# Two transformer blocks with gated linear attention, recurrence, windowed attention and feed-forward

A Trainium2 kernel in Tile, and a series of changes to it. Each change is traced through the code, then its result is given.

The kernel runs two blocks over 1024 tokens in two halves of 512 columns, with the fp32 operands of `gemm_tok` and `product` split into a float32r high and low part and three matmuls per product. In `ffn_out` the 22 hidden slices are taken in the blocks of `FF_BLOCKS`: a "P" block multiplies plainly, and a "W" block forms each 2 × 2 group of outputs from seven products in Winograd's form. `forms` builds the seven operands from hidden slices, `supply` yields the seven operands from weights in the order in which `product` takes them, and `gather` adds the results from PSUM into the SBUF tiles `x[m][q]`. Side work such as `forms` and `residue` consists of generators in `self.bg`, of which the first advances by one step at each `self.tick()` and all are emptied by `self.drain()`. The framework records every access to a tile in program order and places the semaphore waits between engines and DMAs from that record.

## The inputs

The reference program's inputs, by name, type and shape:

~~~text
x: float32 [1, 1024, 1024]
c: float32 [1, 1024]
ctx: float32 [1, 256, 1024]
c_ctx: float32 [1024]
w_ada: float32 [1, 1024, 6144]
b_ada: float32 [1, 6144]
norm1_g: float32 [1, 1024]
w_in: float32 [1, 1024, 7200]
ln_v_g: float32 [1, 1024]
ln_v_b: float32 [1, 1024]
w_spatial: float32 [1, 8, 128, 128]
b_spatial: float32 [1, 8, 128]
w_alpha_f: float32 [1, 16, 512]
b_alpha_f: float32 [1, 512]
w_alpha_b: float32 [1, 16, 512]
b_alpha_b: float32 [1, 512]
gla_norm_g: float32 [1, 1024]
w_branch_a: float32 [1, 1024, 1024]
w_branch_b: float32 [1, 1024, 1024]
w_out: float32 [1, 1024, 1024]
norm2_g: float32 [1, 1024]
w_ffn_in: float32 [1, 1024, 5632]
w_ffn_out: float32 [1, 2816, 1024]
final_norm_g: float32 [1024]
norm_mix_g_2: float32 [1, 1024]
w_in_2: float32 [1, 1024, 5632]
b_gate_2: float32 [1, 2048]
conv_w_2: float32 [1, 4, 1024]
conv_b_2: float32 [1, 1024]
lru_lambda_2: float32 [1, 2, 1024]
lru_wa_2: float32 [1, 2, 16, 64, 64]
lru_ba_2: float32 [1, 2, 1024]
lru_wx_2: float32 [1, 2, 16, 64, 64]
lru_bx_2: float32 [1, 2, 1024]
attn_sink_2: float32 [1, 16]
w_out_2: float32 [1, 1024, 1024]
norm_ffn_g_2: float32 [1, 1024]
w_ffn_in_2: float32 [1, 1024, 5632]
w_ffn_out_2: float32 [1, 2816, 1024]
norm_final_g_2: float32 [1024]
~~~

## The kernel

This version passes the check below. Parts that the changes do not touch are left out, as marked.

~~~python
from collections import deque
from contextlib import ExitStack
import numpy as np
import concourse.bass as bass
import concourse.tile as tile
from concourse import mybir
from concourse.masks import make_identity
F32 = mybir.dt.float32
F32R = mybir.dt.float32r
I32 = mybir.dt.int32
AF = mybir.ActivationFunctionType
ALU = mybir.AluOpType
PSUM = bass.MemoryType.PSUM
P = 128
T = 1024
TC = 256
D = 1024
KT = D // P
FF = 2816
FT = FF // P
NH = 4
DK = 128
EPS = 1e-6
WINDOW = 128
FF_BLOCKS = (("P", 3), ("W", 6), ("P", 3), ("W", 6), ("P", 4))
LEAD = 5
ROWS = (6, 5)
WAITS = ((2, 2, 4), (2, 3, 8), (0, 0, 8))
HQ = 512
QS = (0, 1)
_VEC = [
# ... lines 32 to 37 left out
_VOFF = {}
# ... lines 39 to 42 left out
NV = _n
def hs(q):
    return slice(q * HQ, q * HQ + HQ)
class Prog:
# ... lines 47 to 56 left out
    def pool(self, ctx, name, bufs, **k):
        if k.get("space") != bass.MemoryType.DRAM:
            k["reuse_waits"] = "tile"
        return ctx.enter_context(self.tc.tile_pool(name=name, bufs=bufs, **k))
    def banks(self, ctx, mm, ax, tag):
        self.pm = self.pool(ctx, "pm" + tag, mm, space=PSUM)
        self.pa = self.pool(ctx, "pa" + tag, ax, space=PSUM)
    def mm_bank(self):
        return self.pm.tile([P, HQ], F32, name="mm")
    def ax_bank(self):
        return self.pa.tile([P, HQ], F32, name="ax")
# ... lines 68 to 78 left out
    def slot(self, *dims, dt=F32):
        return self.shaped(self.sp.tile([P, T], dt, name="slot"), dims)
    def slots_of(self, n, *dims, dt=F32):
        return [self.slot(*dims, dt=dt) for _ in range(n)]
    def t512(self, dt=F32):
        return self.tmp.tile([P, HQ], dt, name="t512")
    def half(self, dt=F32):
        return self.gp.tile([P, HQ], dt, name="half")
    def part(self, dt=F32R):
        return self.hp.tile([P, HQ], dt, name="hl")
    def hnew(self, n=8):
        hi, lo = [[None, None] for _ in range(n)], [[None, None] for _ in range(n)]
        for q in QS:
            for k in range(n):
                hi[k][q] = self.hp.tile([P, HQ], F32R, name="hl")
                lo[k][q] = self.hp.tile([P, HQ], F32R, name="hl")
        return hi, lo
    def gnew(self, n, dt):
        return [[self.half(dt), self.half(dt)] for _ in range(n)]
    def vec(self, name, i=0):
        o, w = _VOFF[name]
        return self.vt[:, o + i:o + i + 1]
    def vecs(self, name):
        o, w = _VOFF[name]
        return self.vt[:, o:o + w]
    def dram(self, name, shape, dt=F32):
        return self.dr.tile(shape, dt, name=name)
    def unit(self, src, kt=8, width=P, eng=None, raw=None, into=None):
        nc = self.nc
        self.loads += 1
        self.flush(False)
        n = kt * width
        v = lambda t: t[:, :n].rearrange("p (k c) -> p k c", c=width)
        r = v(self.raw.tile([P, 1024], F32, name="raw") if raw is None else raw)
        if src is not None:
            nc.sync.dma_start(r, src.rearrange("p (k c) -> p k c", c=width))
        hi, lo = (v(t) for t in into or [self.wp.tile([P, 1024], F32R, name=nm) for nm in ("wh", "wl")])
        nc.scalar.copy(hi, r)
        self.last_split = (eng or nc.gpsimd).tensor_tensor(lo, r, hi.bitcast(F32), op=ALU.subtract).ins
        return hi, lo
    def wide(self, src, eng=None, raws=(None, None)):
        return [self.unit(src[i], kt=4, width=256, eng=eng if i else None, raw=raws[i]) for i in range(2)]
    def gemm(self, o, w, h, l, q, kt=8, s=slice(None), mid=None):
# ... lines 122 to 129 left out
    def gemm_tok(self, o, ws, h, l, t):
        mm = self.nc.tensor.matmul
        q, s = t // 4, slice((t % 4) * P, (t % 4 + 1) * P)
        for k in range(8):
            wh, wl = ws[k // 4]
            mm(o, h[k][q][:, s], wh[:, k % 4], start=k == 0, stop=False)
            mm(o, l[k][q][:, s], wh[:, k % 4], start=False, stop=False)
            mm(o, h[k][q][:, s], wl[:, k % 4], start=False, stop=k == 7)
    def proj(self, src, fn, mid=None):
        w = []
        def chunk(q):
            if not q:
                w.append(self.unit(src))
            ps = self.mm_bank()
            self.gemm(ps, w[0], self.h, self.l, q, mid=mid)
            fn(ps, q)
        return [lambda q=q: chunk(q) for q in QS]
    def split(self, hi, lo, x, eng=None):
        self.nc.scalar.copy(hi, x)
        (eng or self.nc.vector).tensor_tensor(lo, x, hi.bitcast(F32), op=ALU.subtract)
    def tick(self, n=1):
        for _ in range(n):
            while self.bg:
                try:
                    next(self.bg[0])
                    break
                except StopIteration:
                    self.bg.popleft()
    def drain(self, together=False):
        while self.bg:
            self.tick()
            if together:
                self.bg.rotate(-1)
    def store(self, dst, src):
        self.lag.append((self.loads + 2, dst, src))
    def flush(self, every=True):
        while self.lag and (every or self.lag[0][0] <= self.loads):
            _, dst, src = self.lag.popleft()
            self.nc.sync.dma_start(dst, src)
    def step(self, chunks, n=1):
        for c in chunks:
            c()
            self.tick(n)
    def square_into(self, acc, src, first, scale=1.0, eng=None):
        nc = self.nc
        dst = acc if first else self.t512()[:, :src.shape[-1]]
        self.last_square = nc.scalar.activation(dst, src, AF.Square, scale=scale).ins
        if not first:
            (eng or nc.gpsimd).tensor_tensor(acc, acc, dst, op=ALU.add)
    def squares(self, acc, src, eng):
        for i, s in enumerate(src):
            self.square_into(acc, s, i == 0, eng=eng)
        return acc
    def token_sums(self, accs, ps, o):
        nb = accs[0].shape[-1] // P
        for b in range(nb):
            for i, a in enumerate(accs):
                self.nc.tensor.matmul(ps[:, o + b:o + b + 1], a[:, b * P:b * P + P], self.ones[:, 0:1],
                                      start=i == 0, stop=i == len(accs) - 1)
    def rsqrt(self, x):
        V = self.nc.vector
        n = x.shape[-1]
        y, t = self.sm.tile([P, 8], F32, name="rsy")[:, :n], self.sm.tile([P, 8], F32, name="rst")[:, :n]
# ... lines 193 to 200 left out
    def spread(self, r):
        nb = r.shape[-1]
        ps = self.ax_bank()[:, :nb * P]
        for b in range(nb):
            self.nc.tensor.transpose(ps[:, b * P:b * P + P], r[:, b:b + 1].to_broadcast([P, P]), self.ident)
        return ps
    def rstd(self, accs, n=D):
# ... lines 208 to 211 left out
        ms = self.sm.tile([P, 8], F32, name="ms")[:, :nb]
# ... lines 213 to 216 left out
    def now(self, steps):
        while True:
            try:
                next(steps)
            except StopIteration as e:
                return e.value
# ... lines 223 to 232 left out
    def norm(self, q, acc, A, B=None):
        nc = self.nc
        V = nc.vector
# ... lines 236 to 240 left out
        def normed(k, h):
            x = self.x[k][q]
            V.scalar_tensor_tensor(h, x, A(k), rs, op0=ALU.mult, op1=ALU.mult)
            if B is not None:
                nc.scalar.activation(h, h, AF.Identity, bias=B(k))
            return h
        def parts(n, k, src, eng):
            new = self.half if n in ("T1", "T3", "T4") else self.part
            self.X[n][k] = hi, lo = new(F32R), new(F32R)
            self.split(hi, lo, src, eng=eng)
# ... lines 251 to 270 left out
    def constants(self):
        nc, cst = self.nc, self.cst
        self.vt = cst.tile([P, NV], F32, name="vt")
        nc.sync.dma_start(self.vt, self.I["vec"])
        self.ident = cst.tile([P, P], F32, name="ident")
        make_identity(nc, self.ident)
        self.ones = cst.tile([P, P], F32, name="ones")
        nc.vector.memset(self.ones, 1.0)
        self.sink = cst.tile([P, 16], F32, name="sinks")
        nc.sync.dma_start(self.sink, self.I["sink"].partition_broadcast(P))
    def ada_first(self):
        nc, cst = self.nc, self.cst
        V = nc.vector
        self.A1, self.B1 = (cst.tile([P, 8, 2], F32, name=n) for n in ("A1", "B1"))
        self.mod = cst.tile([P, 32], F32, name="mod")
# ... lines 286 to 288 left out
        pick = cst.tile([P, 3], F32, name="pick")
# ... lines 290 to 293 left out
        for s in QS:
# ... lines 295 to 319 left out
            A, B = self.A1[:, js], self.B1[:, js]
# ... lines 321 to 325 left out
    def ada_one(self, m):
        nc = self.nc
        self.ada_sum()
        r = self.raw.tile([P, 1024], F32, name="raw")
        nc.sync.dma_start(r, self.I["w_ada"][m])
        a = self.ap.tile([P, P], F32, name="ada")
# ... lines 332 to 335 left out
    def ada_sum(self):
        if self.ada_part:
            nc = self.nc
            m, a = self.ada_part
            ps = self.ax_bank()[:, :1]
            nc.tensor.matmul(ps, a, self.ones[:, 0:1], start=True, stop=True)
            nc.vector.tensor_scalar(self.mod[:, m:m + 1], ps, self.vec("b_ada", 16 + m), None, op0=ALU.add)
            self.ada_part = None
    def ada_last(self):
        V = self.nc.vector
        self.ada_sum()
        self.A2 = self.cst.tile([P, 8], F32, name="A2")
        V.tensor_scalar(self.A2, self.mod[:, 16:24], 1.0, None, op0=ALU.add)
        V.tensor_tensor(self.A2, self.A2, self.vecs("norm2_g"), op=ALU.mult)
        self.g1h = self.cst.tile([P, 8], F32, name="g1h")
        V.tensor_scalar(self.g1h, self.mod[:, 0:8], 0.5, None, op0=ALU.mult)
    def start(self):
        nc, I = self.nc, self.I
        self.sc = self.cst.tile([P, 8, 2], F32, name="sc")
# ... lines 355 to 369 left out
        def modulated(ks):
            for k in ks:
                self.modulated(ct[k], rc, self.A1[:, k, 1:2], self.B1[:, k, 1:2], self.hc[k][0], self.lc[k][0],
                               eng=nc.gpsimd if k in (1, 3) else None)
# ... lines 374 to 388 left out
    def first_weights(self):
        nc, I = self.nc, self.I
        r = self.raw.tile([P, 1024], F32, name="raw")
# ... lines 392 to 404 left out
    def load_latents(self, q):
        for k in range(0, 8, 2):
            t = self.slot(2, HQ)
            self.nc.sync.dma_start(t, self.I["xT"][k:k + 2, :, hs(q)].rearrange("k p t -> p k t"))
            self.x0[q].extend([t[:, 0], t[:, 1]])
# ... lines 410 to 453 left out
    def low_rank(self, waf, st, h, l, n, q):
        nc = self.nc
        w = min(HQ, n)
        ps = self.mm_bank()[:96, :w]
        self.gemm(ps, waf, h, l, q)
        so = st[:, q * HQ:q * HQ + w]
        nc.scalar.copy(so, ps)
        nc.vector.tensor_tensor(so[32:64], ps[32:64], so[32:64].bitcast(F32), op=ALU.subtract)
# ... lines 462 to 475 left out
    def latent_decays(self, stl, zs):
        for d in QS:
            out = yield from self.decays(stl, T, zs, d)
            for h, b in enumerate(out):
                self.store(self.bdr[d, h], b)
            yield
# ... lines 482 to 484 left out
        def values(h):
            return self.wide(I["w_vv"][h], eng=nc.vector, raws=(self.slot(), self.slot()))
# ... lines 487 to 509 left out
    def context_states(self, st, zs):
        nc = self.nc
        self.Si = self.slots_of(2, NH, 256)
        for d in QS:
# ... lines 514 to 526 left out
            for h in range(NH):
# ... lines 528 to 531 left out
                S = self.Si[d][:, h]
# ... lines 533 to 536 left out
    def ends(self, c, d):
        nc = self.nc
        end = 0 if d else 63
        tot = c[:, :, end:end + 1]
        et = self.sm.tile([P, 16], F32, name="et")
        es = self.sm.tile([P, 8], F32, name="es")
        nc.scalar.activation(et, tot.rearrange("p a o -> p (a o)"), AF.Exp, scale=1 / 16)
        e2 = et.rearrange("p (s o) -> p s o", o=2)
        nc.vector.tensor_tensor(es, e2[:, :, 0], e2[:, :, 1], op=ALU.mult)
        return tot, e2, es
# ... lines 547 to 555 left out
    def gla_consts(self):
# ... lines 557 to 559 left out
        for d in QS:
            nc.gpsimd.memset(self.zm[d], 0.0)
            m = self.mkp.tile([P, P], I32, name=f"mk{d}")
# ... lines 563 to 567 left out
        self.ghalf = self.cst.tile([P, 8], F32, name="ghalf")
        nc.vector.tensor_scalar(self.ghalf, self.vecs("gla_norm_g"), 0.5, None, op0=ALU.mult)
    def gla_proj(self, h, B):
        nc, I = self.nc, self.I
        out = []
        for nm, scale in (("q", DK ** -0.5), ("k", 1.0)):
            def evac(ps, q, nm=nm, scale=scale):
                if not q:
                    B[nm] = self.slot()
                nc.scalar.activation(B[nm][:, hs(q)], ps, AF.Copy, scale=scale)
# ... lines 578 to 605 left out
    def gla_dir(self, h, d, B, X):
# ... lines 607 to 629 left out
        S = [x for t in self.slots_of(2, 4, 256) for x in (t[:, i] for i in range(4))]
# ... lines 631 to 666 left out
    def gla_head(self, h, B):
        nc = self.nc
        X = self.gla_decayed(h, 0, B)
        yield
        yield
        for d in QS:
            steps = self.gla_dir(h, d, B, X)
            next(steps)
            if not d:
                X = self.gla_decayed(h, 1, B)
# ... lines 677 to 710 left out
    def gate_unit(self, nm, m, dst):
        nc = self.nc
        def evac(ps, q):
            s = self.t512()
            nc.scalar.activation(s, ps, AF.Tanh, scale=0.5)
            nc.scalar.dma_start(dst[m][:, hs(q)], s)
        return self.proj(self.I[nm][m], evac)
    def phase_a(self):
        with ExitStack() as ctx:
# ... lines 720 to 724 left out
            def take(n):
                r = gates[:n]
                del gates[:n]
                return r
# ... lines 729 to 733 left out
            B = [{} for _ in range(NH + 1)]
# ... lines 735 to 753 left out
    def load_heads(self, parts):
        self.flush()
        for k in range(6):
            r = self.slot()
            self.nc.sync.dma_start(r, self.bout[k])
            for q in QS:
                self.split(parts[0][k][q], parts[1][k][q], r[:, hs(q)], eng=self.nc.gpsimd if k % 2 else None)
            yield
# ... lines 762 to 773 left out
    def spatial(self):
        nc, I = self.nc, self.I
        V = nc.vector
        v = [[self.half().rearrange("p (n c) -> p n c", c=P) for _ in QS] for _ in range(8)]
        stats = self.cst.tile([P, 8, 8, 6], F32, name="lnst")
# ... lines 779 to 793 left out
        mv = self.cst.tile([P, 8, 2], F32, name="lnmv")
        for n in range(8):
            V.bn_aggr(mv[:, n], stats[:, n])
        ms = self.sm.tile([P, 8], F32, name="ms")
# ... lines 798 to 810 left out
        for g in range(8):
# ... lines 812 to 818 left out
            def u_evac(ps, q):
                u = self.t512()
                nc.scalar.activation(u, ps, AF.Gelu)
                px = self.ax_bank()
                for i in range(4):
                    nc.tensor.matmul(px[:, i * P:i * P + P], v[g][q][:, i], ws[g // 4][:, g % 4], start=True, stop=True)
                t = self.t512()
                V.scalar_tensor_tensor(t.rearrange("p (a b) -> p a b", b=P), px.rearrange("p (a b) -> p a b", b=P),
                                       self.vec("ln_v_g", g), cb[g // 4][:, g % 4:g % 4 + 1].to_broadcast([P, 4, P]),
# ... lines 828 to 833 left out
    def merge1(self, ah, al):
        nc, I = self.nc, self.I
        h, l = self.hnew()
        for m in range(8):
            w = self.unit(I["w_ba"][m])
            for q in QS:
                sg, yb = self.t512(), self.t512()
                nc.sync.dma_start(sg, self.sga[m][:, hs(q)])
                nc.sync.dma_start(yb, self.ybd[m][:, hs(q)])
                ps = self.mm_bank()
                self.gemm(ps, w, ah, al, q)
# ... lines 845 to 849 left out
        self.residual(I["xT"], I["w_o"], h, l, lambda m: self.g1h[:, m:m + 1], lambda q, acc: self.norm(
            q, acc, lambda k: self.A2[:, k:k + 1], lambda k: self.mod[:, 8 + k:9 + k]))
    def residual(self, src, wo, h, l, scale, norm):
        nc = self.nc
        x = self.x = [[None, None] for _ in range(8)]
        self.xs = self.dram(f"xs{self.loads}", [8, P, T])
        for q in QS:
            for k in range(8):
                x[k][q] = self.half()
                nc.sync.dma_start(x[k][q], src[k][:, hs(q)])
        for q in QS:
            acc = self.half()
            for m in range(8):
                w = self.unit(wo[m])
                ps = self.mm_bank()
                self.gemm(ps, w, h, l, q)
                self.tick()
                nc.vector.scalar_tensor_tensor(x[m][q], ps, scale(m), x[m][q], op0=ALU.mult, op1=ALU.add)
                self.square_into(acc, x[m][q], m == 0, eng=nc.vector if m > 5 else None)
                nc.scalar.dma_start(self.xs[m][:, hs(q)], x[m][q])
            self.bg.append(norm(q, acc))
    def ffn_in(self, wi, hid):
        nc = self.nc
        V = nc.vector
        add, sub = ALU.add, ALU.subtract
        nf = FT
        def load(f, i, j):
            r = self.half()
            nc.sync.dma_start(r, wi[2 * f + i][:, hs(j)])
            return r
        def total(a, b, op):
            s = self.half()
            V.tensor_tensor(s, a, b, op=op)
            return s
        def parts(*srcs):
            hi, lo = (self.wp.tile([P, 1024], F32R, name=nm) for nm in ("wh", "wl"))
            out = []
            for i, s in enumerate(srcs):
                h, l = hi[:, hs(i)], lo[:, hs(i)]
                self.split(h, l, s, eng=nc.gpsimd)
                out.append([t.rearrange("p (k c) -> p k c", c=P) for t in (h, l)])
            return out
        banks = [0]
        def product(w, n):
            mm = nc.tensor.matmul
            self.tick()
            banks[0] += 1
            o = self.mm_bank() if banks[0] % 2 else self.ax_bank()
            wh, wl = w
            for k, (h, l) in enumerate(self.X[n]):
                mm(o, wh[:, k], h, start=k == 0, stop=False)
                mm(o, wh[:, k], l, start=False, stop=False)
                mm(o, wl[:, k], h, start=False, stop=k == 3)
            return o
        def copied(a):
            t = self.half()
            nc.scalar.copy(t, a)
            return t
        def gate(a):
            s = self.t512()
            nc.scalar.activation(s, a, AF.Silu)
            return s
        def hidden(f, q, s, c):
            V.tensor_tensor(s, s, c, op=ALU.mult)
            self.store(hid[f][:, hs(q)], s)
        raws, todo, ready = {}, [], deque()
        seen = [0]
        def ahead(f):
            self.loads += 1
            self.flush(False)
            for g in (f, f + 1):
                if g < nf and g not in raws and (g == f or f >= LEAD - 1):
                    raws[g] = [load(g, i, j) for i in QS for j in QS]
            a11, a12, a21, a22 = raws.pop(f)
            s1 = total(a21, a22, add)
            s2 = total(s1, a11, sub)
            s3 = total(a11, a21, sub)
            s4 = total(a12, s2, sub)
            todo.extend([s2, s1, s3, a22, s4] if f < LEAD else [a11, s2, s1, s3, a22, a12, s4])
        def fill():
            while len(ready) < 7 and (todo or seen[0] < nf):
                while len(todo) < 2 and seen[0] < nf:
                    ahead(seen[0])
                    seen[0] += 1
                ready.extend(parts(*todo[:2]))
                del todo[:2]
        def weights():
            fill()
            return ready.popleft()
        first = []
        for f, (w1, w2) in enumerate([parts(load(f, 0, 0), load(f, 0, 1)) for f in range(LEAD)]):
            t = copied(product(w1, "B11"))
            s = total(t, product(w2, "B21"), add)
            nc.scalar.activation(s, s, AF.Silu)
            first.append((t, s))
            if not f:
                ahead(0)
                seen[0] = 1
        for f in range(nf):
            if f < LEAD:
                t, s0 = first[f]
            else:
                t = copied(product(weights(), "B11"))
            u2 = total(t, product(weights(), "T2"), add)
            p5 = product(weights(), "T1")
            u3 = total(u2, product(weights(), "T3"), add)
            c22 = total(u3, p5, add)
            V.tensor_tensor(u2, u2, p5, op=add)
            V.tensor_tensor(u3, u3, product(weights(), "T4"), op=sub)
            if f >= LEAD:
                V.tensor_tensor(t, t, product(weights(), "B21"), op=add)
                s0 = gate(t)
            hidden(f, 0, s0, u3)
            V.tensor_tensor(u2, u2, product(weights(), "B22"), op=add)
            hidden(f, 1, gate(u2), c22)
    def ffn_out(self, wo, hid, xs, scale, pieces, squares, norm, extra=lambda: iter(())):
        nc = self.nc
        V = nc.vector
        add, sub = ALU.add, ALU.subtract
        x = self.x = [[None, None] for _ in range(8)]
        full = slice(0, HQ)
        starts = [sum(n for _, n in FF_BLOCKS[:i]) for i in range(len(FF_BLOCKS))]
        def plain(f0, n, H):
            i = 0
            for q in QS:
                for f in range(n):
                    t = self.half()
                    nc.sync.dma_start(t, hid[f0 + f][:, hs(q)])
                    H[0][f][q], H[1][f][q] = hi, lo = self.half(F32R), self.half(F32R)
                    self.split(hi, lo, t, eng=nc.gpsimd if i % 2 else None)
                    i += 1
                    yield
        def forms(f0, n, X):
            n //= 2
            for nm in ("B11", "B21", "T1", "T2", "T3", "T4", "B22"):
                X[nm] = []
                for k in range(n):
                    new = self.half if nm == "B11" or nm == "B21" and k < n - 1 else self.part
                    X[nm].append((new(F32R), new(F32R)))
            def load(k):
                B = []
                for f in (k, n + k):
                    for q in QS:
                        B.append(self.t512() if k % 2 else self.half())
                        nc.sync.dma_start(B[-1], hid[f0 + f][:, hs(q)])
                return B
            B = [load(k) for k in range(min(n, 2))]
            yield
            for k in range(n):
                b11, b12, b21, b22 = B.pop(0)
                parts = lambda nm, t, eng=None: self.split(*X[nm][k], t, eng=eng)
                parts("B11", b11)
                parts("B22", b22, nc.gpsimd)
                yield
                V.tensor_tensor(b11, b12, b11, op=sub)
                nc.gpsimd.tensor_tensor(b12, b22, b12, op=sub)
                parts("T1", b11)
                V.tensor_tensor(b22, b22, b11, op=sub)
                yield
                parts("B21", b21)
                parts("T2", b22)
                yield
                V.tensor_tensor(b21, b21, b22, op=sub)
                parts("T3", b12, nc.gpsimd)
                parts("T4", b21)
                if k + 2 < n:
                    B.append(load(k + 2))
                yield
        def block(bi):
            kind, n = FF_BLOCKS[bi]
            H = {} if kind == "W" else ([[None, None] for _ in range(n)], [[None, None] for _ in range(n)])
            return H, (forms if kind == "W" else plain)(starts[bi], n, H)
        space = []
        def room(w):
            if not space:
                hi, lo = (self.wp.tile([P, 1024], F32R, name=nm) for nm in ("wh", "wl"))
                space.extend((hi[:, hs(i)][:, :w], lo[:, hs(i)][:, :w]) for i in QS)
            return space.pop(0)
        def supply():
            for bi, ((kind, n), f0) in enumerate(zip(FF_BLOCKS, starts)):
                cols = slice(f0 * P, (f0 + n) * P)
                if bi == len(FF_BLOCKS) - 1:
                    kept = []
                    for m in range(8):
                        with self.tc.issue_after(self.last_square):
                            kept.append(self.unit(wo[m][:, cols], kt=n, into=[self.part(), self.part()]))
                        yield kept[m], 2
                    for _ in pieces[1:]:
                        for w in kept:
                            yield w, 2
                    return
                if kind == "P":
                    space.clear()
                    for m in range(8):
                        yield self.unit(wo[m][:, cols], kt=n), 2
                    continue
                w = n // 2 * P
                held = None
                for p in range(4):
                    self.loads += 1
                    self.flush(False)
                    raw = [self.raw.tile([P, 1024], F32, name="raw") for _ in QS]
                    for i in QS:
                        nc.sync.dma_start(raw[i][:, :n * P], wo[2 * p + i][:, cols])
                    (a11, a12), (a21, a22) = ((r[:, :w], r[:, w:2 * w]) for r in raw)
                    def done(src):
                        hi, lo = room(w)
                        self.split(hi, lo, src, eng=nc.gpsimd)
                        return [t.rearrange("p (k c) -> p k c", c=P) for t in (hi, lo)], 1
                    yield done(a11)
                    s1 = self.t512()[:, :w]
                    V.tensor_tensor(s1, a21, a22, op=add)
                    yield done(s1)
                    if held:
                        yield held
                    h12 = done(a12)
                    V.tensor_tensor(a21, a11, a21, op=sub)
                    V.tensor_tensor(a11, s1, a11, op=sub)
                    V.tensor_tensor(a12, a12, a11, op=sub)
                    yield done(a11)
                    yield done(a12)
                    if p < 3:
                        yield h12
                        yield done(a21)
                        held = done(a22)
                    else:
                        yield done(a21)
                        yield h12
                        yield done(a22)
        source, ready = supply(), deque()
        def weights():
            while sum(n for _, n in ready) < 7:
                w = next(source, None)
                if w is None:
                    break
                ready.append(w)
            return ready.popleft()[0]
        banks = [0]
        def bank():
            banks[0] += 1
            return self.mm_bank() if banks[0] % 2 else self.ax_bank()
        def product(xs, onto=None):
            mm = nc.tensor.matmul
            wh, wl = weights()
            o = bank() if onto is None else onto
            go = {} if onto is None else {"skip_group_check": True}
            for k, (h, l) in enumerate(xs):
                mm(o, wh[:, k], h, start=k == 0 and onto is None, stop=False, **go)
                mm(o, wh[:, k], l, start=False, stop=False, **go)
                mm(o, wl[:, k], h, start=False, stop=k == len(xs) - 1, **go)
            self.tick()
            return o
        def gather(m, q, s, po, eng=V):
            xx = x[m][q][:, s]
            if scale is None:
                eng.tensor_tensor(xx, po, xx, op=add)
            else:
                V.scalar_tensor_tensor(xx, po, scale(m), xx, op0=ALU.mult, op1=add)
        def residue():
            was = None
            for m, q in [(m, q) for m in range(8) for q in QS] + [(None, None)]:
                if was:
                    V.tensor_tensor(was[0], was[0], was[1], op=add)
                if m is not None:
                    was = x[m][q], self.half()
                    nc.sync.dma_start(was[1], xs[m][:, hs(q)])
                    yield
        nxt = block(0)
        self.now(nxt[1])
        self.flush()
        for bi, (kind, nb) in enumerate(FF_BLOCKS[:-1]):
            H = nxt[0]
            nxt = block(bi + 1)
            if bi == 3:
                self.bg.append(residue())
            self.bg.append(nxt[1])
            if bi == 1:
                self.bg.append(extra())
            if kind == "P":
                for m in range(8):
                    w = weights()
                    for q in QS:
                        po = bank()
                        self.gemm(po, w, *H, q, kt=nb)
                        self.tick()
                        if bi:
                            gather(m, q, full, po)
                        else:
                            x[m][q] = self.half()
                            nc.scalar.activation(x[m][q], po, AF.Copy, scale=1.0 if scale is None else scale(m))
            else:
                last = None
                def ends():
                    m, u = last
                    gather(m + 1, 0, full, product(H["T4"], u))
                for m in range(0, 8, 2):
                    u = product(H["B11"])
                    gather(m, 0, full, u)
                    v = product(H["T1"])
                    t = self.t512()
                    nc.scalar.activation(t, v, AF.Copy, scale=1.0 if scale is None else scale(m + 1))
                    nc.gpsimd.tensor_tensor(x[m + 1][1], x[m + 1][1], t, op=add)
                    if last:
                        ends()
                    product(H["T2"], u)
                    gather(m, 1, full, u)
                    product(H["B22"], v)
                    gather(m, 1, full, v)
                    if m < 6:
                        gather(m, 0, full, product(H["B21"]))
                    product(H["T3"], u)
                    gather(m + 1, 1, full, u)
                    if m == 6:
                        gather(m, 0, full, product(H["B21"]))
                    last = m, u
                ends()
            self.drain()
        nb = FF_BLOCKS[-1][1]
        self.turn = []
        for q, s in pieces:
            accs = [self.half()[:, :s.stop - s.start] for _ in squares]
            for m in range(8):
                w = weights()
                po = bank()[:, :s.stop - s.start]
                self.gemm(po, w, *nxt[0], q, kt=nb, s=s)
                self.tick()
                gather(m, q, s, po)
                for a, sc in zip(accs, squares):
                    self.square_into(a, x[m][q][:, s], m == 0, scale=sc(m), eng=V if a is accs[0] and s == full or not q or m > 5 else None)
                if (q, m) in ((0, 7), (1, 4)):
                    self.turn.append(self.last_square)
            self.bg.append(norm(q, s, accs))
    def ffn(self, wi, wo, *a):
        hid = self.dram(f"hid{self.loads}", [FT, P, T])
        self.ffn_in(wi, hid)
        self.ffn_out(wo, hid, self.xs, *a)
    def block1(self):
        with ExitStack() as ctx:
# ... lines 1188 to 1195 left out
            gg = self.cst.tile([P, 8], F32, name="gg")
# ... lines 1197 to 1203 left out
    def between(self, q, accs, gg):
        nc = self.nc
        V = nc.vector
        x = self.x
        if not q:
            self.h, self.l = ([[None, None] for _ in range(8)] for _ in QS)
        yield
# ... lines 1211 to 1213 left out
        ms = self.sm.tile([P, 8], F32, name="ms")
# ... lines 1215 to 1220 left out
        yield
        if not q:
            yield
        b2, b1 = self.spread(rr), self.spread(r1)
        for k in range(8):
            self.h[k][q], self.l[k][q] = hi, lo = self.part(), self.part()
            t = self.t512()
            V.scalar_tensor_tensor(t, x[k][q], gg[:, k:k + 1], b2, op0=ALU.mult, op1=ALU.mult)
            self.split(hi, lo, t, eng=nc.gpsimd if k % 4 else None)
# ... lines 1230 to 1235 left out
    def lru_consts(self):
        nc, cst = self.nc, self.cst
        e, z, z2, s, m = (self.sm.tile([P, 16], F32, name=f"lc{i}", bufs=1) for i in range(5))
        lam = self.vecs("lru_lambda_2")
        nc.scalar.activation(e, lam, AF.Abs)
        nc.scalar.activation(e, e, AF.Exp, scale=-1.0)
        nc.vector.tensor_scalar(z, e, 2.0, None, op0=ALU.add)
        nc.vector.reciprocal(z, z)
# ... lines 1244 to 1252 left out
        self.c8, self.n8, self.hba, self.hbx, self.hbz = (cst.tile([P, 16], F32, name=f"lk{i}") for i in range(5))
        for dst, src, f in ((self.c8, s, -4.0), (self.n8, s, 4.0), (self.hba, self.vecs("lru_ba_2"), 0.5),
                            (self.hbx, self.vecs("lru_bx_2"), 0.5), (self.hbz, self.vecs("b_gate_2"), 0.5)):
            nc.vector.tensor_scalar(dst, src, f, None, op0=ALU.mult)
    def lru_front(self, j, F):
        nc = self.nc
        V = nc.vector
        def evac(ps, q):
            if not q:
                F["u"] = self.slot()
            u = F["u"]
            nc.scalar.copy(u[:, hs(q)], ps)
            if not q:
                return
            uc = F["uc"] = self.slot()
# ... lines 1268 to 1275 left out
    def lru_gates(self, j, F):
        nc = self.nc
        def chunk(d):
            if not d:
                F["w"] = self.unit(self.I["w2_lru"][j], kt=4)
            wh, wl = F["w"]
            i = 8 * d + j
            F["t", d], F["i", d] = self.slots_of(2)
            for t, dst, bias in ((0, F["t", d], self.hba), (1, F["i", d], self.hbx)):
                w = (wh[:, 2 * d + t:2 * d + t + 1], wl[:, 2 * d + t:2 * d + t + 1])
                for q in QS:
                    ps = self.ax_bank()
                    self.gemm(ps, w, *F["c"], q, kt=1)
                    nc.scalar.activation(dst[:, hs(q)], ps, AF.Tanh, bias=bias[:, i:i + 1], scale=0.5)
        return [lambda d=d: chunk(d) for d in QS]
    def lru_rest(self, j, F):
        nc = self.nc
        V = nc.vector
        def decay(d):
            i = 8 * d + j
            c8, n8 = self.c8[:, i:i + 1], self.n8[:, i:i + 1]
            tr = F["t", d]
            a = F["a", d] = self.slot()
            nc.scalar.activation(a, tr, AF.Exp, bias=c8, scale=c8)
            nc.scalar.activation(tr, tr, AF.Tanh, bias=n8, scale=n8)
            V.scalar_tensor_tensor(F["i", d], F["i", d], 1.0, F["uc"], op0=ALU.add, op1=ALU.mult)
        def rate(d):
            for q in QS:
                b, tr = self.t512(), F["t", d][:, hs(q)]
                nc.scalar.activation(b, F["a", d][:, hs(q)], AF.Square)
                V.scalar_tensor_tensor(b, tr, 0.0, b, op0=ALU.max, op1=ALU.mult)
                V.scalar_tensor_tensor(tr, tr, 0.0, b, op0=ALU.max, op1=ALU.add)
        def root(d):
            nc.scalar.activation(F["t", d], F["t", d], AF.Sqrt, scale=0.25)
        def scan(d):
            a, b, o = F["a", d], F["t", d], F["i", d]
            V.tensor_tensor(b, b, o, op=ALU.mult)
            if d:
                V.tensor_tensor_scan(o[:, ::-1], a[:, ::-1], b[:, ::-1], 0.0, op0=ALU.mult, op1=ALU.add)
                nc.gpsimd.tensor_tensor(F["i", 0], F["i", 0], F["i", 1], op=ALU.add)
            else:
                V.tensor_tensor_scan(o, a, b, 0.0, op0=ALU.mult, op1=ALU.add)
        return [lambda: decay(0), lambda: (rate(0), decay(1)), lambda: rate(1), lambda: (root(0), root(1)),
                lambda: (scan(0), scan(1))]
    def attention_consts(self):
        nc, cst = self.nc, self.cst
        it, dist, mk = (t[:, :384] for t in (self.t512(), self.half(), self.half()))
        it = it.bitcast(I32)
        nc.gpsimd.iota(it, pattern=[[-1, 384]], base=P, channel_multiplier=1)
# ... lines 1325 to 1328 left out
        for i in range(16):
            t = self.half()[:, :384]
            nc.vector.scalar_tensor_tensor(t, dist, -2.0 ** (-0.5 * (i + 1)), mk, op0=ALU.mult, op1=ALU.add)
            yield
            nc.sync.dma_start(self.abias[i // 2][:, i % 2], t)
    def keys_values(self):
        nc, I = self.nc, self.I
# ... lines 1336 to 1339 left out
        for q in QS:
            for t in (4 * q, 4 * q + 2):
# ... lines 1342 to 1344 left out
                self.tick()
                b = self.t512()
                nc.scalar.copy(b, ps)
                nc.scalar.dma_start(self.vd[:, t:t + 2], b.rearrange("p (s c) -> p s c", c=256))
            for u in range(2):
                if not q:
                    with self.tc.issue_after(self.turn[1]):
                        wk.append(self.unit(I["w2_k"][u]))
                ps = self.mm_bank()
                self.gemm(ps, wk[u], self.h, self.l, q)
                self.tick()
                b = self.t512()
                nc.scalar.copy(b, ps)
                for e in QS:
                    nc.scalar.dma_start(self.kd[2 * u + e][:, hs(q)], b[64 * e:64 * e + 64])
    def att_group(self, G):
        nc = self.nc
        kh, kl = (self.kq.tile([P, T], F32R, name="kq") for _ in QS)
# ... lines 1363 to 1369 left out
        vhl = self.vp.tile([P, T], F32R, name="vhl").rearrange("p (n c) -> p n c", c=P)
        self.split(vhl[:, :, 0:64], vhl[:, :, 64:128], b)
        return kh, kl, vhl
    def att_pair(self, j, F):
        nc = self.nc
        def evac(ps, q):
            if not q:
                F["q"] = [self.kq.tile([P, T], F32R, name="kq") for _ in QS]
            for e in QS:
                a, b = slice(64 * e, 64 * e + 64), slice(64 - 64 * e, 128 - 64 * e)
                t = F["q"][e][:, hs(q)]
                nc.scalar.activation(t[a], ps[a], AF.Copy, scale=0.125)
                nc.vector.scalar_tensor_tensor(t[b], ps[a], 0.125, t[a].bitcast(F32), op0=ALU.mult, op1=ALU.subtract)
        return self.proj(self.I["w2_q"][j], evac, self.tick)
    def att_scores(self, j, n, K, Q):
        nc = self.nc
        V = nc.vector
# ... lines 1387 to 1390 left out
        p = self.pp.tile([P, 2, 384], F32, name="p")[:, :, :w]
        st = self.sm.tile([P, 8], F32, name="ast")
        mx, nm, dn, es = (st[:, 2 * i:2 * i + 2] for i in range(4))
        sk = self.sink[:, 2 * j:2 * j + 2]
        for e in QS:
            ps = self.pc.tile([P, HQ], F32, name="sc")[:, :w]
# ... lines 1397 to 1410 left out
    def att_turned(self, n, p):
        nc = self.nc
        nb = p.shape[-1] // P
        tt = self.pp.tile([P, 2, 2, 3 * P], F32R, name="pt")
        for e in QS:
            pt = self.pc.tile([P, HQ], F32, name="sc")[:, :nb * P]
# ... lines 1417 to 1420 left out
    def att_values(self, n, K, X, o):
# ... lines 1422 to 1425 left out
        po = self.po.tile([P, 256], F32, name="po")
# ... lines 1427 to 1430 left out
        t = self.pp.tile([P, 2, P], F32, name="ot", bufs=1)
# ... lines 1432 to 1434 left out
    def attention(self, j, K, F):
        bias = self.pp.tile([P, 2, 384], F32, name="bias", bufs=1)
        self.nc.sync.dma_start(bias, self.abias[j])
        Q = F["q"], bias
# ... lines 1439 to 1441 left out
        for n in range(8):
# ... lines 1443 to 1446 left out
            X = self.att_turned(n, p)
# ... lines 1448 to 1450 left out
    def gates(self, j, F):
        nc, I = self.nc, self.I
        V = nc.vector
        held = []
        def g_evac(ps, q):
            held.append(ps)
            if q:
                F["g"] = self.slot()
                for i in QS:
                    nc.scalar.activation(F["g"][:, hs(i)], held[i], AF.Gelu_apprx_tanh)
        def za_evac(ps, q):
            t, h, g = self.t512(), F["i", 0][:, hs(q)], F["g"][:, hs(q)]
            nc.scalar.activation(t, ps, AF.Tanh, bias=self.hbz[:, j:j + 1], scale=0.5)
            V.scalar_tensor_tensor(g, t, 1.0, g, op0=ALU.add, op1=ALU.mult)
            nc.gpsimd.tensor_tensor(h, h, g, op=ALU.mult)
        def zb_evac(ps, q):
            if not q:
                F["z"] = self.slot()
            nc.scalar.activation(F["z"][:, hs(q)], ps, AF.Tanh, bias=self.hbz[:, 8 + j:9 + j], scale=0.5)
        return self.proj(I["w2_g"][j], g_evac, self.tick) + self.proj(I["w2_z"][j], za_evac, self.tick) + self.proj(I["w2_z"][8 + j], zb_evac, self.tick)
    def merged(self, j, F):
        nc = self.nc
        for q in QS:
            o, z, h = (F[k][:, hs(q)] for k in ("o", "z", ("i", 0)))
            nc.vector.scalar_tensor_tensor(o, z, 1.0, o, op0=ALU.add, op1=ALU.mult)
            nc.gpsimd.tensor_tensor(o, o, h, op=ALU.add)
            self.store(self.mgd[j][:, hs(q)], o)
    def mixers(self):
        with ExitStack() as ctx:
# ... lines 1480 to 1487 left out
            F = [{} for _ in range(9)]
            def front(j):
                return self.lru_front(j, F[j]) + self.att_pair(j, F[j]) + self.lru_gates(j, F[j])
            K = self.att_group(0)
            self.step(front(0))
            rest = self.lru_rest(0, F[0])
            for j in range(8):
                if j and j % 2 == 0:
                    K = self.att_group(j // 2)
# ... lines 1497 to 1553 left out
    def run(self):
        with ExitStack() as ctx:
            self.constants()
            self.block1()
            self.block2()
def _units(w):
    k, m = w.shape
    return w.reshape(k // 128, 128, m // 128, 128).transpose(2, 1, 0, 3).reshape(m // 128, 128, k)
def _wide(w):
    m = w.shape[1] // 256
    return w.reshape(2, 4, 128, m, 256).transpose(3, 0, 2, 1, 4).reshape(m, 2, 128, 1024)
def _cols(v):
    return np.asarray(v).reshape(-1, 128).T
# ... lines 1567 to 1617 left out
def kernel(**inputs):
# ... lines 1619 to 1622 left out
    ins = {
        k: nc.dram_tensor(f"in_{k}", v.shape, mybir.dt.from_np(v.dtype), kind="ExternalInput").ap()
        for k, v in arrays.items()
    }
    out = nc.dram_tensor("out", (KT, P, T), F32, kind="ExternalOutput").ap()
# ... lines 1628 to 1633 left out
~~~

## The check

Each version is built for the chip and then run in the instruction-level simulator with its race detector on. The run must end, and the outputs must be finite and agree with the reference within bounds. A version can fail by a data race (a PSUM bank conflict among them), a semaphore race, a deadlock, NaN or inf, wrong values, a read of memory that it has not written, or a refusal by the build. The simulator fills memory that was never written with NaN and refuses most reads of bytes that still belong to an earlier tile. Tile gives a tile its slot at its first write; tiles of one tag take their slots in the order in which the code first writes them, while other ready work may be reordered; a deadlock over slots is found when the kernel is built.

## Change 1, to the kernel above

~~~diff
--- before.py
+++ after.py
@@ -1009,7 +1009,7 @@
                 parts("B21", b21)
                 parts("T2", b22)
                 yield
-                V.tensor_tensor(b21, b21, b22, op=sub)
+                V.tensor_tensor(b21, b22, b21, op=sub)
                 parts("T3", b12, nc.gpsimd)
                 parts("T4", b21)
                 if k + 2 < n:
~~~

The change swaps the operands of the subtraction in `forms` that overwrites `b21` with the source of `T4`, so `b22 - b21` replaces `b21 - b22`. Two things are to be checked: whether the sign of `T4` agrees with the way `ends` accumulates `product(H["T4"], u)` into `u`, and whether `parts("B21", b21)` has read `b21` before the in-place write replaces it.

In `forms`, `b22` holds T2 = B22 - B12 + B11 when the changed line runs, and `b21` still holds B21. The line now stores T2 - B21, which `parts("T4", b21)` splits into `H["T4"]`. In the block loop `u` collects a11·B11, then (a21 + a22 - a11)·T2, then (a11 - a21)·(B22 - B12). Multiplied out, this is a21·B11 + a22·T2.

`ends` runs `product(H["T4"], u)` with a22, and its matmuls carry no `start`, so they add. Output (m + 1, 0) needs a21·B11 + a22·B21, which asks for a22·(B21 - T2) to be added. What is added is a22·(T2 - B21), so the sum is off by 2·a22·(T2 - B21).

`parts("B21", b21)` stands one `yield` before the subtraction. Its scalar copy and its vector subtraction are recorded as readers before the in-place write, which waits for them, so `H["B21"]` is right. The odd m of `x[m][0]` receive the wrong sum in both "W" blocks.

Verdict: it gives wrong values.

Result: the version gave wrong values.

~~~text
output 0 (1, 1024, 1024): relative error 5.066e-01 (under 2e-2 is asked for); farthest at (0, 112, 643): 6.072045803070068 for 0.991446316242218
~~~

## Change 2, to the kernel above

~~~diff
--- before.py
+++ after.py
@@ -1106,13 +1106,10 @@
             else:
                 V.scalar_tensor_tensor(xx, po, scale(m), xx, op0=ALU.mult, op1=add)
         def residue():
-            was = None
-            for m, q in [(m, q) for m in range(8) for q in QS] + [(None, None)]:
-                if was:
-                    V.tensor_tensor(was[0], was[0], was[1], op=add)
-                if m is not None:
-                    was = x[m][q], self.half()
-                    nc.sync.dma_start(was[1], xs[m][:, hs(q)])
+            for m in (4, 5, 6, 7, 0, 1, None, 2, 3):
+                for q in QS:
+                    if m is not None:
+                        nc.gpsimd.dma_start(x[m][q], xs[m][:, hs(q)], accum_op=add)
                     yield
         nxt = block(0)
         self.now(nxt[1])
~~~

The change makes `residue` add `xs` into `x[m][q]` by accumulating DMAs on the gpsimd queue, in a new order of `m`, instead of loading into a `half` tile and adding on the vector engine. Two things are to be checked: whether each DMA is ordered against every `gather` and gpsimd update of the same `x[m][q]`, and whether every `(m, q)` is added exactly once before `norm` reads it.

All 16 tiles `x[m][q]` are written at `bi == 0`, and `residue` is queued at `bi == 3`. Each DMA with `accum_op=add` reads and writes one of them, so the framework places waits against the accesses recorded before and after it. That wait is what the Trainium skill's page "DMA: Bandwidth & Descriptors" asks of an accumulating DMA, along with issue from GpSimd.

In program order the DMAs also stand clear of each group. Every product ticks once. Ticks 1 to 8 carry m = 4 to 7, and the products for `m` = 4 begin at tick 14. Ticks 9 to 12 carry m = 0 and 1; the last update of that group, in `ends`, follows tick 9, ahead of `x[1][0]` at 11. Ticks 15 to 18 carry m = 2 and 3; `gather` of (3, 0) follows tick 16, ahead of `x[3][0]` at 17.

The tuple names each of eight m once, giving 16 DMAs in 18 steps, since `None` issues nothing. The block has 28 products, then `self.drain()`. `norm` is appended only afterwards, in the `pieces` loop.

Verdict: it passes the check.

Result: the version passed the check.

## Change 3, to the kernel above

~~~diff
--- before.py
+++ after.py
@@ -1009,7 +1009,7 @@
                 parts("B21", b21)
                 parts("T2", b22)
                 yield
-                V.tensor_tensor(b21, b21, b22, op=sub)
+                V.tensor_tensor(b21, b22, b21, op=sub)
                 parts("T3", b12, nc.gpsimd)
                 parts("T4", b21)
                 if k + 2 < n:
@@ -1044,7 +1044,6 @@
                         yield self.unit(wo[m][:, cols], kt=n), 2
                     continue
                 w = n // 2 * P
-                held = None
                 for p in range(4):
                     self.loads += 1
                     self.flush(False)
@@ -1057,25 +1056,14 @@
                         self.split(hi, lo, src, eng=nc.gpsimd)
                         return [t.rearrange("p (k c) -> p k c", c=P) for t in (hi, lo)], 1
                     yield done(a11)
+                    yield done(a12)
                     s1 = self.t512()[:, :w]
                     V.tensor_tensor(s1, a21, a22, op=add)
-                    yield done(s1)
-                    if held:
-                        yield held
-                    h12 = done(a12)
                     V.tensor_tensor(a21, a11, a21, op=sub)
                     V.tensor_tensor(a11, s1, a11, op=sub)
                     V.tensor_tensor(a12, a12, a11, op=sub)
-                    yield done(a11)
-                    yield done(a12)
-                    if p < 3:
-                        yield h12
-                        yield done(a21)
-                        held = done(a22)
-                    else:
-                        yield done(a21)
-                        yield h12
-                        yield done(a22)
+                    for src in (s1, a11, a21, a22, a12):
+                        yield done(src)
         source, ready = supply(), deque()
         def weights():
             while sum(n for _, n in ready) < 7:
@@ -1088,15 +1076,14 @@
         def bank():
             banks[0] += 1
             return self.mm_bank() if banks[0] % 2 else self.ax_bank()
-        def product(xs, onto=None):
+        def product(xs):
             mm = nc.tensor.matmul
             wh, wl = weights()
-            o = bank() if onto is None else onto
-            go = {} if onto is None else {"skip_group_check": True}
+            o = bank()
             for k, (h, l) in enumerate(xs):
-                mm(o, wh[:, k], h, start=k == 0 and onto is None, stop=False, **go)
-                mm(o, wh[:, k], l, start=False, stop=False, **go)
-                mm(o, wl[:, k], h, start=False, stop=k == len(xs) - 1, **go)
+                mm(o, wh[:, k], h, start=k == 0, stop=False)
+                mm(o, wh[:, k], l, start=False, stop=False)
+                mm(o, wl[:, k], h, start=False, stop=k == len(xs) - 1)
             self.tick()
             return o
         def gather(m, q, s, po, eng=V):
@@ -1138,31 +1125,23 @@
                             x[m][q] = self.half()
                             nc.scalar.activation(x[m][q], po, AF.Copy, scale=1.0 if scale is None else scale(m))
             else:
-                last = None
-                def ends():
-                    m, u = last
-                    gather(m + 1, 0, full, product(H["T4"], u))
                 for m in range(0, 8, 2):
-                    u = product(H["B11"])
-                    gather(m, 0, full, u)
-                    v = product(H["T1"])
                     t = self.t512()
-                    nc.scalar.activation(t, v, AF.Copy, scale=1.0 if scale is None else scale(m + 1))
-                    nc.gpsimd.tensor_tensor(x[m + 1][1], x[m + 1][1], t, op=add)
-                    if last:
-                        ends()
-                    product(H["T2"], u)
-                    gather(m, 1, full, u)
-                    product(H["B22"], v)
-                    gather(m, 1, full, v)
-                    if m < 6:
-                        gather(m, 0, full, product(H["B21"]))
-                    product(H["T3"], u)
-                    gather(m + 1, 1, full, u)
-                    if m == 6:
-                        gather(m, 0, full, product(H["B21"]))
-                    last = m, u
-                ends()
+                    p1 = product(H["B11"])
+                    nc.scalar.copy(t, p1)
+                    gather(m, 0, full, p1)
+                    gather(m, 0, full, product(H["B21"]))
+                    p5 = product(H["T1"])
+                    V.tensor_tensor(t, t, product(H["T2"]), op=add)
+                    u = self.t512()
+                    V.tensor_tensor(u, t, product(H["T3"]), op=add)
+                    gather(m + 1, 1, full, u, nc.gpsimd)
+                    gather(m + 1, 1, full, p5)
+                    V.tensor_tensor(t, t, p5, op=add)
+                    V.tensor_tensor(u, u, product(H["T4"]), op=sub)
+                    gather(m + 1, 0, full, u, nc.gpsimd)
+                    V.tensor_tensor(t, t, product(H["B22"]), op=add)
+                    gather(m, 1, full, t)
             self.drain()
         nb = FF_BLOCKS[-1][1]
         self.turn = []
~~~

The change rewrites the "W" blocks of `ffn_out` so that each product gets its own bank, sums form in `t` and `u`, `T4` is negated, and `supply` yields weights in another order. Two things are to be checked: whether `supply` yields its seven operands in the order in which the `product` calls take them, and whether `t`, `u` and `p5` hold the intended signed sums at each `gather`.

For each `p`, `supply` now yields a11, a12, then `(s1, a11, a21, a22, a12)` after the in-place lines. Those lines make `a21` S3 = a11 - a21, `a11` S2 = s1 - a11 and `a12` S4 = a12 - S2; of the three, only S4 reads an overwritten tile, `a11` with S2 in it, as intended. The products take B11, B21, T1, T2, T3, T4, B22. The pairs are therefore a11·B11, a12·B21, s1·T1, S2·T2, S3·T3, a22·T4 and S4·B22, seven per `p` and 28 on both sides.

Call these P1, P2, P5, P6, P7, P4, P3 in that order. Output (m, 0) gets `p1` and P2. `t` starts as P1 and becomes P1 + P6; `u` is then P1 + P6 + P7, and (m + 1, 1) gets `u` plus `p5`. `t` takes `p5` and P3, and (m, 1) gets P1 + P6 + P5 + P3.

`forms` now leaves T4 = T2 - B21, and `u` subtracts P4 before it reaches (m + 1, 0). Since P1 + P6 + P7 = a21·B11 + a22·T2, the result is a21·B11 + a22·B21, as it must be.

Verdict: it passes the check.

Result: the version passed the check.

## Change 4, on top of change 3

~~~diff
--- before.py
+++ after.py
@@ -1076,14 +1076,15 @@
         def bank():
             banks[0] += 1
             return self.mm_bank() if banks[0] % 2 else self.ax_bank()
-        def product(xs):
+        def product(xs, onto=None):
             mm = nc.tensor.matmul
             wh, wl = weights()
-            o = bank()
+            o = bank() if onto is None else onto
+            go = {} if onto is None else {"skip_group_check": True}
             for k, (h, l) in enumerate(xs):
-                mm(o, wh[:, k], h, start=k == 0, stop=False)
-                mm(o, wh[:, k], l, start=False, stop=False)
-                mm(o, wl[:, k], h, start=False, stop=k == len(xs) - 1)
+                mm(o, wh[:, k], h, start=k == 0 and onto is None, stop=False, **go)
+                mm(o, wh[:, k], l, start=False, stop=False, **go)
+                mm(o, wl[:, k], h, start=False, stop=k == len(xs) - 1, **go)
             self.tick()
             return o
         def gather(m, q, s, po, eng=V):
@@ -1093,13 +1094,10 @@
             else:
                 V.scalar_tensor_tensor(xx, po, scale(m), xx, op0=ALU.mult, op1=add)
         def residue():
-            was = None
-            for m, q in [(m, q) for m in range(8) for q in QS] + [(None, None)]:
-                if was:
-                    V.tensor_tensor(was[0], was[0], was[1], op=add)
-                if m is not None:
-                    was = x[m][q], self.half()
-                    nc.sync.dma_start(was[1], xs[m][:, hs(q)])
+            for m in (4, 5, 6, 7, 0, 1, None, 2, 3):
+                for q in QS:
+                    if m is not None:
+                        nc.gpsimd.dma_start(x[m][q], xs[m][:, hs(q)], accum_op=add)
                     yield
         nxt = block(0)
         self.now(nxt[1])
~~~

The change gives `product` an optional `onto` bank with `skip_group_check`, and makes `residue` add `xs` into `x[m][q]` by accumulating gpsimd DMAs. Two things are to be checked: whether each accumulating DMA is ordered against the vector and gpsimd `gather` updates of the same `x[m][q]`, and whether every `product` call still opens and closes its own accumulation group in a fresh bank.

`residue` issues each DMA on `x[m][q]`, a tile written at `bi == 0`, and `accum_op=add` makes the DMA a reader and a writer of it. The `gather` updates on the vector engine or `nc.gpsimd` access the same tile, so the framework places a wait on each side. The Trainium skill's page "DMA: Bandwidth & Descriptors" asks for a wait on the earlier DMA's semaphore where an accumulating DMA stands beside another access of the same bytes.

Seven products tick per `m` of a "W" block. Ticks 1 to 8 carry m = 4 to 7, whose updates begin at tick 15. Ticks 9 to 12 carry m = 0 and 1, whose group ended before tick 8. Steps 13 and 14 are `None`, and ticks 15 to 18 carry m = 2 and 3, whose group ended before tick 15. All 16 pairs are added once, ahead of `self.drain()`.

Every call of the `product` of `ffn_out` in the version it starts from passes only `xs`. So `onto` is `None`, `o` is `bank()` and `go` is empty. `start` falls on the first matmul at k = 0 and `stop` on the third at k = `len(xs) - 1`: one closed group per fresh bank.

Verdict: it passes the check.

Result: the version passed the check.

## Change 5, on top of change 3

~~~diff
--- before.py
+++ after.py
@@ -1044,6 +1044,7 @@
                         yield self.unit(wo[m][:, cols], kt=n), 2
                     continue
                 w = n // 2 * P
+                held = None
                 for p in range(4):
                     self.loads += 1
                     self.flush(False)
@@ -1093,13 +1094,10 @@
             else:
                 V.scalar_tensor_tensor(xx, po, scale(m), xx, op0=ALU.mult, op1=add)
         def residue():
-            was = None
-            for m, q in [(m, q) for m in range(8) for q in QS] + [(None, None)]:
-                if was:
-                    V.tensor_tensor(was[0], was[0], was[1], op=add)
-                if m is not None:
-                    was = x[m][q], self.half()
-                    nc.sync.dma_start(was[1], xs[m][:, hs(q)])
+            for m in (4, 5, 6, 7, 0, 1, None, 2, 3):
+                for q in QS:
+                    if m is not None:
+                        nc.gpsimd.dma_start(x[m][q], xs[m][:, hs(q)], accum_op=add)
                     yield
         nxt = block(0)
         self.now(nxt[1])
~~~

The change sets `held = None` in `supply` and makes `residue` add `xs` into `x[m][q]` by accumulating gpsimd DMAs in a new order of `m`. Two things are to be checked: whether each accumulating DMA is ordered against the vector and gpsimd `gather` updates of the same `x[m][q]`, and whether the sequence with its `None` entry adds every `(m, q)` exactly once before the last block.

No line of `supply` in the version it starts from reads `held`, so its assignment reaches no instruction. In `residue`, each `nc.gpsimd.dma_start(x[m][q], ...)` with `accum_op=add` both reads and writes a tile that `gather` also reads and writes. The framework orders such accesses in program order with semaphore waits. The completion wait is the one which the Trainium skill's page "DMA: Bandwidth & Descriptors" demands, and that page lets only GpSimd issue accumulating DMAs.

At `bi == 3` the queue is empty from the previous `self.drain()`, so `residue` advances at the first tick. A pair of rows takes seven ticks: m = 0 and 1 use 1 to 7, m = 2 and 3 use 8 to 14. The DMAs for m = 4 to 7 come at ticks 1 to 8, before their updates start at 15. Those for m = 0 and 1 come at 9 to 12, and those for m = 2 and 3 at 15 to 18, after theirs.

The tuple holds 0 to 7 once each, over both `q`: 16 additions. `None` spends two steps without a DMA. The 18 steps fit in 28 ticks, so the last block starts with every addition issued.

Verdict: it passes the check.

Result: the version passed the check.
